# A change to a kernel

A Trainium2 kernel in raw Bass. Each change is traced through the code before it is run; then its result is given, and at the end why.

## The inputs

From the reference program:

~~~python
D_MODEL = 1024
BATCH = 1
SEQ = 256
DEPTH = 1
GRID_W = 64
CTX_LEN = 256
RMS_EPS = 1e-6
N_MOD = 6
NA_HEADS = 8
NA_HEAD_DIM = 64
NA_WIDTH = NA_HEADS * NA_HEAD_DIM
WIN_ROWS = 8
WIN_COLS = 16
NA_QCB = 16
NA_KCB = 32
HG_HEADS = 4
HG_DK = 128
HG_DV = 128
HG_KEY_WIDTH = HG_HEADS * HG_DK
HG_WIDTH = HG_HEADS * HG_DV
HG_CHUNK = 64
GQA_Q_HEADS = 8
GQA_KV_HEADS = 2
GQA_HEAD_DIM = 64
GQA_Q_WIDTH = GQA_Q_HEADS * GQA_HEAD_DIM
GQA_KV_WIDTH = GQA_KV_HEADS * GQA_HEAD_DIM
GQA_BLOCK = 128
ROPE_THETA = 10000.0
N_BRANCHES = 3
BRANCH_W = 512
N_GROUPS = 4
EXPERTS_PER_GROUP = 4
N_EXPERTS = N_GROUPS * EXPERTS_PER_GROUP
TOP_K = 2
EXPERT_HIDDEN = 512
IN_SPLITS = (NA_WIDTH, NA_WIDTH, NA_WIDTH,
             HG_KEY_WIDTH, HG_KEY_WIDTH, HG_KEY_WIDTH, HG_WIDTH, HG_WIDTH,
             GQA_Q_WIDTH, GQA_KV_WIDTH, GQA_KV_WIDTH,
             D_MODEL, D_MODEL, D_MODEL)
kernel_name = 'hybrid_na_hgrn2_gqa_hmoe_dit'
_drawn_inputs = setup_inputs
def setup_inputs(seed: int = 0) -> dict:
    key = jax.random.key(seed)
    ks = iter(jax.random.split(key, 32))
    d = D_MODEL
    def nrm(shape, s):
        return jax.random.normal(next(ks), shape, jnp.float32) * s
    return {
        'x': nrm((BATCH, SEQ, d), 1.0),
        'c': nrm((BATCH, d), 1.0),
        'ctx': nrm((BATCH, CTX_LEN, d), 1.0),
        'c_ctx': nrm((d,), 1.0),
        'w_ada': nrm((DEPTH, d, N_MOD * d), 0.5 * d ** -0.5),
        'b_ada': nrm((DEPTH, N_MOD * d), 0.02),
        'g_mix': 1.0 + nrm((DEPTH, d), 0.1),
        'g_ffn': 1.0 + nrm((DEPTH, d), 0.1),
        'w_in': nrm((DEPTH, d, IN_COLS), d ** -0.5),
        'na_rpb': nrm((DEPTH, NA_HEADS, 2 * WIN_ROWS - 1, 2 * WIN_COLS - 1), 0.1),
        'hg_lb_logits': nrm((DEPTH, 2, HG_KEY_WIDTH), 1.0),
        'hg_norm_g': 1.0 + nrm((DEPTH, HG_DV), 0.1),
        'gqa_qnorm_g': 1.0 + nrm((DEPTH, GQA_HEAD_DIM), 0.1),
        'gqa_knorm_g': 1.0 + nrm((DEPTH, GQA_HEAD_DIM), 0.1),
        'w_branch': nrm((DEPTH, N_BRANCHES, BRANCH_W, d), BRANCH_W ** -0.5),
        'w_out': nrm((DEPTH, d, d), d ** -0.5),
        'w_group_router': nrm((DEPTH, d, N_GROUPS), d ** -0.5),
        'b_group_router': nrm((DEPTH, N_GROUPS), 0.01),
        'w_expert_router': nrm((DEPTH, d, N_EXPERTS), d ** -0.5),
        'b_expert_router': nrm((DEPTH, N_EXPERTS), 0.01),
        'w_exp_gate': nrm((DEPTH, N_EXPERTS, d, EXPERT_HIDDEN), d ** -0.5),
        'w_exp_up': nrm((DEPTH, N_EXPERTS, d, EXPERT_HIDDEN), d ** -0.5),
        'w_exp_down': nrm((DEPTH, N_EXPERTS, EXPERT_HIDDEN, d), EXPERT_HIDDEN ** -0.5),
        'g_final': 1.0 + nrm((d,), 0.1),
    }
def setup_inputs(seed=0):
    import zlib
    import numpy as np
    out = dict(_drawn_inputs(seed))
    spreads = {}
    factors = {'b_ada': 3.642,
     'g_mix': 2.972,
     'na_rpb': 8.0,
     'hg_norm_g': 4.031,
     'gqa_qnorm_g': 8.0,
     'gqa_knorm_g': 8.0,
     'b_group_router': 53.874,
     'b_expert_router': 64.0,
     'g_ffn': 4.481}
    for name, (base, spread) in spreads.items():
        noise = np.random.default_rng([zlib.crc32(name.encode()), seed]).standard_normal(out[name].shape)
        drawn = base * np.exp(spread * noise) if base else spread * noise
        out[name] = jnp.asarray(drawn.astype(out[name].dtype))
    for name, factor in factors.items():
        out[name] = (out[name] * factor).astype(out[name].dtype)
    return out
~~~

## The kernel

This version passes the check below. Parts that the changes do not touch are left out, as marked.

~~~python
import numpy as np
import concourse.bass as bass
from concourse import mybir
from concourse.alu_op_type import AluOpType as ALU
from contextlib import ExitStack
F32 = mybir.dt.float32
I32 = mybir.dt.int32
I8 = mybir.dt.int8
U32 = mybir.dt.uint32
ACT = mybir.ActivationFunctionType
AX = mybir.AxisListType
P = 128
D = 1024
KD = D // P
L = 256
# ... lines 16 to 19 left out
HD = 64
NH = 8
HGH = 4
# ... lines 23 to 37 left out
FRONT = ["ff", "fb", "hq", "hg", "hi", "nk", "nq", "nv", "gq", "gkv"]
FRONT += [f"gate{i}" for i in range(6)]
FRONT += ["br0", "br1", "br2", "out0", "out1"]
FSLOTS = 3
SLOTS = 10
SLOT = 4096
RING_SLOTS = (3, 4, 5, 6, 7, 0, 9, 8, 1, 2)
LAP = 2 * len(RING_SLOTS) + 3
# ... lines 46 to 49 left out
SLOT_OF = [n % FSLOTS for n in range(len(FRONT))]
USES = [len([n for n in range(1, len(FRONT)) if SLOT_OF[n] == s]) for s in range(FSLOTS)]
MIXES = 4
# ... lines 53 to 60 stand in the diff
    else:
        n = 2
    return [(name, i, "dve" if name[:2] in ("br", "ou") else "act") for i in range(n)]
FILLS = [f for g in FRONT if g[:3] != "out" for f in group_fills(g)]
# ... lines 65 to 84 stand in the diff
FILLER_AT = {i: [] for i in range(STEPS)}
for _i, _n in enumerate(FILLER):
    FILLER_AT[_i * STEPS // len(FILLER)].append(_n)
G_STEP = [i for i in range(STEPS) if fill_no("gkv", 1) in FILLER_AT[i]][0]
GATE_FILLS = fill_no("gate5", 1)
LEVELS = 8
# ... lines 91 to 101 left out
def shared_no(name, i=0):
    return SHARED.index((name, i))
def build(nc, d):
    ctx = ExitStack()
    with ctx:
        TOTAL = 56470
# ... lines 108 to 113 stand in the diff
        route_bank = (banks[7], banks[6])
        def at(start, *dims):
            n = int(np.prod(dims))
            v = sb[:, start:start + n]
            if len(dims) == 2:
                v = v.rearrange("p (a b) -> p a b", b=dims[1])
            if len(dims) == 3:
                v = v.rearrange("p (a b c) -> p a b c", b=dims[1], c=dims[2])
            return v
        slot = [at(i * SLOT, SLOT) for i in range(9)]
        A0 = FSLOTS * SLOT
        na_k = at(A0, 4, 2 * L)
# ... lines 126 to 131 stand in the diff
        probs = at(A0 + 9216, 2, 512)
        probsT = at(A0 + 8192, 2, 512)
        ada_mix = [at(o, KD, 512) for o in (A0, A0 + SLOT, A0 + 2 * SLOT)]
        gkv = at(A0 + 11264, 4, 256)
        B0 = A0 + 3 * SLOT
        hT = at(B0, KD, 2 * L)
        F0 = B0 + 4096
        T_lat = at(F0, 8, L)
        forget = at(F0, 2, 8, L)
# ... lines 141 to 146 stand in the diff
        o_sb, o_tmp = at(F0, 4, L), at(F0 + 1024, 4, L)
        b_rows = at(F0, 2, 512)
        C0 = F0 + 8192
# ... lines 150 to 152 left out
        v_hg = at(C0 + 2048, 4, 512)
        x_nat = at(C0 + 2048, NT, D)
        ada_rows = at(C0 + 2048, 2, 512)
        AT = at(C0 + 4096, 4, 512)
# ... lines 157 to 159 left out
        g_sq = at(C0 + 4096, 1536)
# ... lines 161 to 170 left out
        na_q = at(C0 + 9216, 4, L)
# ... lines 172 to 177 stand in the diff
        S_now = [at(C0 + 12288 + 256 * i, NT, P) for i in range(2)]
# ... lines 179 to 190 left out
        def sm(name):
            o, dims = SM[name]
            return small[:, o:o + int(np.prod(dims))] if len(dims) == 1 else at(E0 + o, *dims)
# ... lines 194 to 205 left out
        lb_e, lb_p = keep(8), keep(8)
        warm = keep(1)
        g_ms = keep(24)
        nmax = keep(32)
        sums = keep(32)
# ... lines 211 to 231 left out
        ada_part = [spare[:, i, :] for i in range(2)]
# ... lines 233 to 248 left out
        def sem(name):
            return ctx.enter_context(nc.semaphore(name))
        x_in = [sem(f"x_in{i}") for i in range(4)]
        mix_in, ff_in = [sem(f"mix_in{i}") for i in range(MIXES)], [sem(f"ff_in{i}") for i in range(4)]
        first_in = sem("first_small_in")
        mix_ready, mix_out = sem("mix_ready"), sem("mix_out")
# ... lines 255 to 257 left out
        w_in_ = [sem(f"weights_in{i}") for i in range(FSLOTS)]
        place_in = [sem(f"place_in{i}") for i in range(LAP)]
# ... lines 260 to 276 stand in the diff
        sig_gates = sem("sig_gates")
# ... lines 278 to 302 left out
        part_sum, fin_bias_ready, fin_root, fin_rec = [sem(n) for n in ("part_sum", "fin_bias_ready", "fin_root", "fin_rec")]
# ... lines 304 to 314 stand in the diff
            first, n = u % LAP, 512 * len(b)
            if first < 2 * len(RING_SLOTS):
                start = 2048 * (first % 2) + 512 * b[0]
                return slot[RING_SLOTS[first // 2]][:, start:start + n]
# ... lines 319 to 332 left out
        def _(sp):
# ... lines 334 to 356 left out
            for g in range(MIXES):
                sp.dma_start(ada_mix[g].rearrange("p a b -> p (a b)"), d["ada_mix"][g, :, :]).then_inc(mix_in[g], 16)
                cols = slice(1024 * g, 1024 * g + 1024)
                sp.dma_start(slot[0][:, cols], d["front_w"][0, :, cols]).then_inc(ff_in[g], 16)
# ... lines 361 to 363 left out
            for n, name in enumerate(FRONT):
                if name == "ff":
                    continue
                if earlier(n):
                    sp.wait_ge(fill_ready, multiplied(FRONT[earlier(n)[-1]]))
# ... lines 369 to 376 left out
                if name == "out0":
                    load_both(3)
                    sp.wait_ge(routes_ready, 1)
                    sp.wait_ge(gqa_ready, 1)
# ... lines 381 to 385 left out
                s = SLOT_OF[n]
                sp.dma_start(slot[s][:, 0:cols], d["front_w"][n, :, 0:cols]).then_inc(w_in_[s], 16)
                if name == "hq":
                    sp.wait_ge(ones_set, 1)
# ... lines 390 to 402 stand in the diff
                    sp.dma_start(row5.rearrange("p (a b) -> p a b", a=2), d["b_rows"][:, 2:4, :]).then_inc(row5_in, 16)
                    sp.dma_start(x_nat, d["x_nat"]).then_inc(xnat_in, 16)
            sp.wait_ge(out_by["dve"], 4)
            load_unit(9)
            sp.wait_ge(fill_ready, multiplied("br2"))
            load_both(5)
            load_both(6)
            sp.wait_ge(out_by["dve"], 12)
            load_both(7)
            sp.wait_ge(fill_ready, multiplied("out0"))
# ... lines 413 to 444 left out
        def _(pool):
            steps = [0]
            def link(ins):
                steps[0] += 1
                ins.then_inc(p_step, 1)
                pool.wait_ge(p_step, steps[0])
            pool.wait_ge(small_in, 16)
            for c_, s_, g in ((qcos, qsin, "gqn"), (kcos, ksin, "gkn")):
                gn = sm(g).unsqueeze(1).broadcast_to([P, NT, HD])
                gs = sm(g + "_swapped").unsqueeze(1).broadcast_to([P, NT, HD])
# ... lines 455 to 462 stand in the diff
                    pool.wait_ge(xy_ready, LEVELS + 2)
                if q == 4 * PARTS:
                    pool.wait_ge(shared_out, shared_no("kc", 3) + 1)
                w = ada_part[q % 2].rearrange("p (k c) -> p k c", k=PART_K)
# ... lines 467 to 472 left out
                ins.then_inc(ada_part_used, 1)
                pool.wait_ge(ada_part_used, q + 1)
                if q % PARTS == PARTS - 1:
                    pool.sem_inc(ada_summed, 1)
            pool.wait_ge(g_tab, 1)
            pool.wait_ge(g_rec, 1)
# ... lines 479 to 519 left out
        def _(act):
            act.dma_start(cvec, d["cvec"]).then_inc(c_in, 16)
            act.dma_start(small[:, 0:SMALL_FIRST], d["small_w"][:, 0:SMALL_FIRST]).then_inc(first_in, 16)
            for k in range(0, KD, 2):
                act.wait_ge(x_in[k // 2], 16)
                act.activation(sq[:, k, :], hT[:, k, :], ACT.Square).then_inc(sq_by["act"], 1)
# ... lines 526 to 531 left out
            act.activation(rstd_row, pv_bank[:, :], ACT.Sqrt, bias=sm("eps"), scale=1.0 / D).then_inc(rms_root, 1)
            for g in range(MIXES):
                act.wait_ge(mix_ready, g + 1)
# ... lines 535 to 542 stand in the diff
                ps = banks[BANK_OF[n]]
                act.wait_ge(fill_ready, n + 1)
                two = ps[:, :].rearrange("p (a b) -> p a b", a=2)
                done = out_by["act"]
                if name in ("ff", "fb"):
                    act.activation(forget[:, :, 4 * (name == "fb") + i, :], two, ACT.Sigmoid).then_inc(done, 1)
                elif name in ("hq", "hg"):
# ... lines 550 to 565 stand in the diff
                    act.activation(gkv[:, 2 * i:2 * i + 2, :], two, ACT.Copy).then_inc(done, 1)
                elif name[:4] == "gate":
                    c = 4 * int(name[4:]) + 2 * i
                    if c == 0:
                        act.wait_ge(shared_out, shared_no("s0", 1) + 1)
                    act.activation(gates[:, c:c + 2, :], two, ACT.Copy).then_inc(done, 1)
            def level_keys(v):
                m = 1 << (v - 1)
# ... lines 574 to 591 stand in the diff
                               shared[shared_no("osq", i) % 2][:, :].rearrange("p (a b) -> p a b", a=2),
                               ACT.Sqrt, bias=sm("eps"), scale=1.0 / P).then_inc(shared_out, 1)
            for i in range(STEPS):
                for e in range(2):
# ... lines 596 to 598 left out
                    act.activation(probs[:, e, :], score[e][:, :], ACT.Exp, bias=nmax[:, 2 * i + e:2 * i + e + 1],
                                   accum_out=sums[:, 2 * i + e:2 * i + e + 1]).then_inc(exp_ready, 1)
# ... lines 601 to 608 stand in the diff
                               ACT.Sigmoid).then_inc(sig_gates, 1)
            act.activation(stat[:, 4:5], sm("eps"), ACT.Sqrt)
            for t in range(NT):
                for i in range(2):
# ... lines 613 to 622 left out
                    if i == 0:
                        act.activation(x1_bias[:, t:t + 1], x1_part[:, u:u + 1], ACT.Identity, bias=sm("eps"),
                                       scale=1.0 / D).then_inc(x1_bias_ready, 1)
                act.wait_ge(x1_bias_ready, t + 1)
                act.activation(stat[:, t:t + 1], x1_part[:, u:u + 1], ACT.Sqrt, bias=x1_bias[:, t:t + 1],
                               scale=1.0 / D).then_inc(x1_root, 1)
            act.wait_ge(x1_rec, NT)
            act.wait_ge(xT_ready, 2 * NT + 1)
            act.activation(x_nat[:, 1, :], x_nat[:, 1, :], ACT.Copy, scale=x1_inv[:, 1:2]).then_inc(xn_ready, 1)
            act.wait_ge(gexp_in, 1)
            act.activation(r_eg, r_eg, ACT.Exp).then_inc(gexp_out, 1)
            act.wait_ge(gexp_in, 2)
            act.activation(r_d, r_d, ACT.Exp).then_inc(gexp_out, 1)
            def pair(n):
                act.wait_ge(gate_ready, n + 1)
                act.wait_ge(he_ready, n)
                act.activation(sl, banks[2][:, :], ACT.Silu).then_inc(silu_ready, 1)
# ... lines 640 to 662 left out
            for t in range(NT):
# ... lines 664 to 667 left out
                act.activation(stat[:, 2 + t:3 + t], fin_part[:, NT + t:NT + t + 1], ACT.Sqrt, bias=fin_bias[:, t:t + 1],
                               scale=1.0 / D).then_inc(fin_root, 1)
# ... lines 670 to 677 left out
        def _(pe):
            def take_slot(n):
                pe.wait_ge(w_in_[SLOT_OF[n]], 16 * len([m for m in earlier(n) + [n] if m]))
            def lhs(w, k, c, width=512):
                return w[:, k * width + c:k * width + c + P]
            def fill(n, ks=range(KD)):
                name, i, _ = FILLS[n]
                ps = banks[BANK_OF[n]]
# ... lines 686 to 696 stand in the diff
                    for c in range(2):
# ... lines 698 to 704 stand in the diff
                elif name == "gkv":
                    for c in range(2):
                        for k in range(KD):
                            t = 2 * i + c
                            ins = pe.matmul(ps[:, c * 256:(c + 1) * 256], hT[:, k, t * P:(t + 1) * P],
                                            w[:, k * 256:(k + 1) * 256], start=(k == 0), stop=(k == KD - 1))
                elif name[:2] == "br":
                    b = int(name[2])
                    src = (aT, bT, cT)[b]
                    for c in range(2):
                        for k in range(4):
                            ins = pe.matmul(ps[:, c * L:(c + 1) * L], lhs(w, k, (2 * i + c) * P, D), src[:, k, :],
                                            start=(k == 0), stop=(k == 3))
                elif name[:3] == "out":
                    for k in ks:
                        if name == "out0" and i == 0 and k % 2 == 0:
                            pe.wait_ge(out_by["dve"], 8 + k // 2 + 1)
                        ins = pe.matmul(ps[:, :], yT[:, k, i * P:(i + 1) * P], w[:, k * 512:(k + 1) * 512],
                                        start=(k == 0), stop=(k == KD - 1))
# ... lines 724 to 729 stand in the diff
                return shared[n % 2]
            def level(v):
                pe.wait_ge(xy_ready, v + 1)
                pe.wait_ge(k_level_ready, v)
                for t in range(NT):
                    ps = take_shared(shared_no(f"lev{v}", t))
                    for h in range(HGH):
                        o = h * L + t * P
                        if v == 0:
                            kk, qq = k_both[:, h, t * P:(t + 1) * P], QR[:, h, t * P:(t + 1) * P]
                        else:
                            kk = k_level[:, h, t * P:(t + 1) * P]
                            qq = two_halves(A0 + 7168 + HALF + o, HALF, 1 << (v - 1), P)
                        ins = pe.matmul(ps[:, h * P:(h + 1) * P], kk, qq, start=True, stop=True)
                    ins.then_inc(shared_ready, 1)
            def across():
                pe.wait_ge(xy_ready, LEVELS + 1)
# ... lines 747 to 753 left out
            def ctx_keys(parts):
                pe.wait_ge(kc_ready, 1)
                for q in parts:
# ... lines 757 to 759 left out
                        ins = pe.transpose(ps[:, h * P:(h + 1) * P], Kc[:, dr * 4 + h, t * P:(t + 1) * P], ident)
# ... lines 761 to 767 stand in the diff
                        for t in range(NT):
                            ins = pe.matmul(ps[:, h * P:(h + 1) * P], kc_tile(dr, t, h), v_hg[:, NT + t, h * P:(h + 1) * P],
# ... lines 770 to 774 left out
            def outputs():
                pe.wait_ge(xy_ready, LEVELS + 2)
# ... lines 777 to 796 left out
            def turn_gqa_queries():
                pe.wait_ge(gqa_ready, 1)
                for i in range(2):
                    ps = take_shared(shared_no("gqT", i))
                    for r in range(2):
                        for t in range(NT):
                            src = gq[:, t, (2 * i + r) * P:(2 * i + r + 1) * P]
# ... lines 804 to 810 left out
            def ada_turn(g):
                pe.wait_ge(ada_summed, POOLED.index(g) + 1)
                ps = take_shared(shared_no("ada", g))
                src = ada_place(g)
# ... lines 815 to 829 left out
            def turn_probs(i):
                for e in range(2):
# ... lines 832 to 834 left out
                        ins = pe.transpose(ps[:, c * P:(c + 1) * P], probs[:, e, c * P:(c + 1) * P], ident)
# ... lines 836 to 841 stand in the diff
                for j in range(4):
                    for e in range(2):
                        v = na_v[:, j, (2 * c + e) * HD:(2 * c + e + 1) * HD] if kind == "na" else \
                            gkv[:, j, P + e * HD:P + (e + 1) * HD]
# ... lines 846 to 848 left out
            def mix(g):
                pe.wait_ge(mix_in[g], 16)
                if g > 1:
                    pe.wait_ge(mix_out, g - 1)
# ... lines 853 to 857 left out
            def mix_turn(g):
                pe.wait_ge(mix_out, g + 1)
# ... lines 860 to 879 left out
            for k in range(KD):
                g = k // MIX_K
                pe.wait_ge(h_ready, k + 1)
                if k % 2 == 0:
                    pe.wait_ge(ff_in[k // 2], 16)
                for i in range(4):
# ... lines 886 to 893 left out
                    if k == KD - 1:
                        ins.then_inc(fill_ready, 1)
            pe.wait_ge(small_in, 16)
            for n in range(4, fill_no("hg", 1)):
                fill(n)
# ... lines 899 to 920 stand in the diff
                scores(i)
# ... lines 922 to 1152 left out
        def _(dve):
            steps = [0]
            def link(ins):
                steps[0] += 1
                ins.then_inc(v_step, 1)
                dve.wait_ge(v_step, steps[0])
# ... lines 1159 to 1168 left out
            def add_ada(g):
                n = shared_no("ada", g)
                ps = shared_wait(n)
                if g in ROW_GROUPS:
# ... lines 1173 to 1175 left out
                    dst = row2[:, 512 * r:512 * r + 512]
                    dve.tensor_tensor(dst, ps[:, :], b_rows[:, r, :], ALU.add).then_inc(shared_out, 1)
                else:
                    parts, dst = ps[:, :].rearrange("p (c q) -> p c q", c=4), mod[:, 4 * g:4 * g + 4, 0]
                    dve.tensor_reduce(dst, parts, AX.X, ALU.add).then_inc(shared_out, 1)
            b_ada = sm("b_ada")
            dve.wait_ge(first_in, 16)
            for g in range(MIXES):
# ... lines 1184 to 1189 left out
                dve.sem_inc(shared_out, 1)
                both = mod[:, 0:2 * KD, :].rearrange("p (a b) s -> p a b s", a=2)[:, :, ks, :]
                bias = b_ada[:, 0:2 * KD].rearrange("p (a b) -> p a b", a=2)[:, :, ks].unsqueeze(3).broadcast_to([P, 2, MIX_K, 2])
# ... lines 1193 to 1196 left out
                for k in range(KD)[ks]:
                    for s in range(2):
                        ins = dve.tensor_scalar(hT[:, k, s * L:(s + 1) * L], hT[:, k, s * L:(s + 1) * L],
                                                A_mix[:, k, s:s + 1], mod[:, k, s:s + 1], ALU.mult, ALU.add)
# ... lines 1201 to 1208 stand in the diff
            link(dve.tensor_scalar(span, lower, -1.0, 1.0, ALU.mult, ALU.add))
            for dr in range(2):
                name = ("ff", "fb")[dr]
                for h in range(HGH):
                    j = dr * 4 + h
                    dve.wait_ge(out_by["act"], emptied(fill_no(name, h))[1])
# ... lines 1215 to 1221 left out
                for h in range(HGH):
                    j = dr * 4 + h
                    dst = kcn[:, j, :]
# ... lines 1225 to 1234 left out
            dve.sem_inc(kc_ready, 1)
            dve.tensor_tensor(k_both, Y[:, 0:4, :], X[:, 4:8, :], ALU.add)
            dve.wait_ge(out_by["act"], emptied(fill_no("hq", 1))[1])
            dve.tensor_tensor(QR, QR, sig_q, ALU.mult).then_inc(silu_hg, 1)
            dve.wait_ge(silu_hg, 1)
# ... lines 1240 to 1247 left out
            dve.tensor_tensor(bT, bT, sig_g, ALU.mult).then_inc(silu_hg, 1)
            def products(v):
                for t in range(NT):
                    n = shared_no(f"lev{v}", t)
                    ps = shared_wait(n)[:, :].rearrange("p (h t) -> p h t", h=HGH)
                    dst = AT[:, t, :].rearrange("p (h t) -> p h t", h=HGH)
                    if v == 0:
                        m = ident.unsqueeze(1).broadcast_to([P, HGH, P])
                        dve.tensor_tensor(dst, ps, m, ALU.mult).then_inc(shared_out, 1)
                    else:
                        m = masks[:, v - 1, :].unsqueeze(1).broadcast_to([P, HGH, P])
                        dve.wait_ge(shared_out, n - 1)
                        dve.copy_predicated(dst, m, ps).then_inc(shared_out, 1)
            def join(v):
# ... lines 1262 to 1267 left out
                left = pairs[:, :, 0:1].broadcast_to([P, nb, m])
                right = pairs[:, :, 1:2].broadcast_to([P, nb, m])
                dve.tensor_tensor(xv[:, :, 1, :], xv[:, :, 1, :], left, ALU.mult)
                ins = dve.tensor_tensor(yv[:, :, 0, :], yv[:, :, 0, :], right, ALU.mult)
                if v < LEVELS:
                    ins.then_inc(xy_ready, 1)
                    dve.tensor_tensor(T_of[v], pairs[:, :, 0], pairs[:, :, 1], ALU.mult).then_inc(v_step, 1)
# ... lines 1275 to 1278 left out
            T_of = [at(F0, 2048)]
            for v in range(1, LEVELS):
# ... lines 1281 to 1286 stand in the diff
                products(v)
# ... lines 1288 to 1293 stand in the diff
                shared_copy(shared_no("lev8", dr), AT[:, NT + dr, :])
            dve.wait_ge(v_step, steps[0])
            dve.wait_ge(xy_ready, LEVELS + 1)
# ... lines 1297 to 1302 stand in the diff
                dve.reciprocal(half, half).then_inc(o_rec, 1)
# ... lines 1304 to 1312 left out
            def gqa_squares():
                wait_emptied(dve, fill_no("gkv", 1))
                q = gq.rearrange("p t n -> p (t n)")
# ... lines 1316 to 1324 stand in the diff
                kind, t, c = UNITS[i]
                if i == 0:
                    dve.wait_ge(bias_in, 16)
                for e in range(2):
# ... lines 1329 to 1335 left out
                    dve.tensor_reduce(nmax[:, u:u + 1], s[:, :], AX.X, ALU.max, negate=True).then_inc(max_ready, 1)
# ... lines 1337 to 1342 left out
            def values_out(k):
                dve.wait_ge(pv_ready, 4 * (k + 1))
                dst = (aT if k < 2 else cT)[:, :, (k % 2) * P:(k % 2 + 1) * P]
                dve.tensor_copy(dst, pv_bank[:, :].rearrange("p (c q) -> p c q", c=4)).then_inc(pv_out, 1)
# ... lines 1347 to 1652 left out
def level_masks():
    i = np.arange(P)
    out = np.zeros((P, LEVELS - 1, P), np.int8)
    for v in range(LEVELS - 1):
        m = 1 << v
        same = (i[:, None] // (2 * m)) == (i[None, :] // (2 * m))
        right = (i // m) % 2 == 1
# ... lines 1660 to 1751 left out
~~~

## The check

Each version is built for the chip and then run in the instruction-level simulator with its race detector on. The run must end, and the outputs must be finite and agree with the reference within bounds. A version can fail by a data race, a semaphore race, a deadlock, NaN or inf, wrong values, a read of memory that it has not written, or a refusal by the build. The simulator fills memory that was never written with NaN and refuses most reads of bytes that still belong to an earlier tile. The race detector takes semaphore waits and drains, with what follows from them, as order. Queue order serves between TensorE's matmuls and transposes, except in the row-tile case below; on another engine it does not order a compute instruction's write after an earlier compute instruction's read, whatever the distance. It also counts as data races, when nothing orders them, two engines on one PSUM bank and 32-partition quadrant, reads included; two matmuls from different row tiles of one tiling mode into one bank and quadrant; and two Pool instructions in which different Q7 cores both read or both write the same 16 partitions, the cores being counted from each operand's start partition. A wait on an engine's compute instruction covers its earlier compute instructions. Most reads of SBUF or PSUM bytes last written under another tensor's name are refused, padding included.

## Change 1, to the kernel above

~~~diff
--- before.py
+++ after.py
@@ -53,8 +53,18 @@
 MIX_K = KD // MIXES
 def earlier(n):
     return [m for m in range(n) if SLOT_OF[m] == SLOT_OF[n]]
+SEVEN = ("hi", "nk", "nv")
+PRODUCTS = 6
+def product_no(name, last):
+    return PRODUCTS * SEVEN.index(name) + last
+def sums_no(name, last):
+    return 7 * SEVEN.index(name) + last
+def operand_no(name, last):
+    return 1 + 4 * SEVEN.index(name) + last
 def group_fills(name):
-    if name in ("ff", "fb", "hi", "nk", "nv"):
+    if name in SEVEN:
+        return [(name, 0, "sums")]
+    if name in ("ff", "fb"):
         n = 4
     elif name[:2] in ("br",):
         n = 4
@@ -65,20 +75,21 @@
 FILLS += [(f"out{i}", t, "dve") for t in range(NT) for i in range(2)]
 PBANKS = 3
 WARM = (7, 4, 1, 3)
-BANK_OF = [7 if f[:2] == ("ff", 3) else n % PBANKS for n, f in enumerate(FILLS)]
+BANK_OF = [{("ff", 3): 7, ("nq", 0): 0, ("nq", 1): 2}.get(f[:2], n % PBANKS) for n, f in enumerate(FILLS)]
 ROW_GROUPS = (4, 5, 10, 11)
 POOLED = (6, 7, 8, 9, 4, 5, 10, 11)
 LOOP_SUMS = 6
 PARTS = 4
 PART_K = KD // PARTS
-PARTS_AFTER = ("hq", "hg", "hi", "nk", "nq", "nv", "gq", "gkv")
+PARTS_BEHIND = {name: range(4 * i, 4 * i + 4) for i, name in enumerate(("hq", "hg", "hi", "nk", "nq", "nv"))}
+PARTS_BEHIND["gq"], PARTS_BEHIND["gate0"] = range(24, 26), range(26, 32)
 def fill_no(name, i=0):
     return [f[:2] for f in FILLS].index((name, i))
 def multiplied(name):
     return max(n for n, f in enumerate(FILLS) if f[0] == name) + 1
 def emptied(n):
     who = FILLS[n][2]
-    return who, sum(f[2] == who for f in FILLS[:n + 1])
+    return who, (7 if who == "sums" else 1) * sum(f[2] == who for f in FILLS[:n + 1])
 UNITS = [(k, t, c) for k in ("na", "gq") for t in range(NT) for c in range(4)]
 STEPS = len(UNITS)
 FILLER = [n for n in range(fill_no("gq"), fill_no("br0"))]
@@ -108,6 +119,7 @@
         sb = ctx.enter_context(nc.sbuf_tensor("sb", [P, TOTAL], F32))
         banks = [ctx.enter_context(nc.psum_tensor(f"bank{i}", [P, 512], F32)) for i in range(8)]
         proj = banks[0:3]
+        part_bank = {2: banks[5], 6: banks[2], 7: banks[6], 5: banks[7]}
         shared = banks[3:5]
         score = banks[5:7]
         pv_bank = banks[7]
@@ -126,6 +138,7 @@
         na_v = at(A0 + 2048, 4, 512)
         sig_q, sig_g = at(A0 + 2048, 4, L), at(A0 + 3072, 4, L)
         na_bias = at(A0 + 4096, NH, RB * GRID)
+        x_sums = [at(A0 + 4096 + 1024 * i, 4, L) for i in range(3)]
         Y = at(A0 + 7168, 8, L)
         X = at(A0 + 9216, 8, L)
         HALF = HGH * L
@@ -141,6 +154,8 @@
         ada_mix.append(at(F0, KD, 512))
         sq = at(F0 + SLOT, KD, 512)
         F_ctx = at(F0 + 2048, 8, L)
+        w_sums = {"hi": [at(A0 + 1024 * i, 4, L) for i in range(2)]}
+        w_sums["nk"] = w_sums["nv"] = [at(F0 + 2048 + 1024 * i, 4, L) for i in range(2)]
         Kc = at(F0 + 4096, 8, L)
         kcn = at(F0 + 6144, 8, L)
         gates = at(F0 + 2048, 3 * KD, L)
@@ -172,6 +187,7 @@
         aT = na_q
         slot.append(at(C0 + 8192, SLOT))
         gq = at(C0 + 10240, NT, 512)
+        x_sums.append(at(C0 + 10240, 4, L))
         gqT = at(C0 + 11264, 4, L)
         cT = gqT
         gkT = at(C0 + 12288, 512)
@@ -260,17 +276,19 @@
         pass_in = [sem(f"pass_in{m}") for m in range(3)]
         ada_in, ada_part_used, ada_summed = [sem("ada_in0"), sem("ada_in1")], sem("ada_part_used"), sem("ada_summed")
         fill_ready = sem("fill_ready")
-        out_by = {"act": sem("fill_out_act"), "dve": sem("fill_out_dve")}
+        out_by = {"act": sem("fill_out_act"), "dve": sem("fill_out_dve"), "sums": sem("fill_out_sums")}
         shared_ready, shared_out = sem("shared_ready"), sem("shared_out")
         rms_ready, rms_root, c_ready = sem("rms_ready"), sem("rms_root"), sem("c_ready")
         h_ready = sem("h_ready")
+        sums_ready = sem("operand_sums_ready")
+        part_ready, part_copied = sem("part_products_ready"), sem("part_products_copied")
         ones_set = sem("ones_set")
-        lb_in, lb_ready = sem("lb_in"), sem("lb_ready")
+        for_root, rooted = sem("for_table_function"), sem("table_function_done")
         silu_hg = sem("silu_hg")
         kc_ready = sem("kc_ready")
         xy_ready, k_level_ready = sem("xy_ready"), sem("k_level_ready")
         o_sq, o_rec, b_ready = sem("o_sq"), sem("o_rec"), sem("b_ready")
-        g_sum, g_root, g_rec, gqa_ready = sem("g_sum"), sem("g_root"), sem("g_rec"), sem("gqa_ready")
+        g_rec, gqa_ready = sem("g_rec"), sem("gqa_ready")
         g_tab = sem("g_tab")
         scores_ready, max_ready, exp_ready = sem("scores_ready"), sem("max_ready"), sem("exp_ready")
         norm_ready, pv_ready, pv_out = sem("norm_ready"), sem("pv_ready"), sem("pv_out")
@@ -304,11 +322,24 @@
         later_passes = sem("later_passes")
         xg_ready, stored = sem("xg_ready_pool"), sem("stored")
         fin_by = {"act": sem("fin_ready_act"), "dve": sem("fin_ready_dve")}
-        v_step, p_step, a_step = sem("vector_step"), sem("pool_step"), sem("scalar_step")
+        v_step, p_step = sem("vector_step"), sem("pool_step")
         block = ctx.enter_context(nc.Block())
         def wait_emptied(eng, n):
             who, count_ = emptied(n)
             eng.wait_ge(out_by[who], count_)
+        def w_part(name, fh, kh):
+            w = slot[SLOT_OF[FRONT.index(name)]].rearrange("p (k f) -> p k f", f=512)
+            return w[:, 4 * kh:4 * kh + 4, 256 * fh:256 * fh + 256]
+        def x_part(kh, th):
+            return hT[:, 4 * kh:4 * kh + 4, L * th:L * th + L]
+        def out_part(name, fh, th):
+            if name == "nk":
+                return na_k[:, 2 * fh:2 * fh + 2, L * th:L * th + L]
+            return (v_hg if name == "hi" else na_v)[:, 2 * th:2 * th + 2, 256 * fh:256 * fh + 256]
+        def product_bank(name, m):
+            if m in part_bank:
+                return part_bank[m]
+            return banks[(m == 4) != (name != "hi")]
         def ada_place(g):
             return ada_sum[g]
         def blocks_of(u, b):
@@ -390,13 +421,13 @@
                     for q in range(2 * NT):
                         sp.dma_start(d["y_rows"][q * P:q * P + P, :].rearrange("p (a b) -> p a b", b=256),
                                      zeros.unsqueeze(1).broadcast_to([P, 4, 256])).then_inc(rows_cleared, 16)
-                if name == "nq":
+                if name == "gkv":
+                    sp.wait_ge(part_ready, product_no("nv", 6))
                     sp.dma_start(na_bias, d["na_bias"]).then_inc(bias_in, 16)
-                if name in PARTS_AFTER:
-                    for q in range(PARTS * PARTS_AFTER.index(name), PARTS * PARTS_AFTER.index(name) + PARTS):
-                        if q > 1:
-                            sp.wait_ge(ada_part_used, q - 1)
-                        sp.dma_start(ada_part[q % 2], d["ada_w"][q, :, :]).then_inc(ada_in[q % 2], 16)
+                for q in PARTS_BEHIND.get(name, ()):
+                    if q > 1:
+                        sp.wait_ge(ada_part_used, q - 1)
+                    sp.dma_start(ada_part[q % 2], d["ada_w"][q, :, :]).then_inc(ada_in[q % 2], 16)
                 if name == "gate2":
                     sp.wait_ge(b_ready, 1)
                     sp.dma_start(b_rows, d["b_rows"][:, 0:2, :]).then_inc(brow_in, 16)
@@ -455,8 +486,43 @@
                 pool.tensor_tensor(c_, sm("cos"), gn, ALU.mult)
                 last = pool.tensor_tensor(s_, sm("sin"), gs, ALU.mult)
             last.then_inc(g_tab, 1)
+            pool.wait_ge(h_ready, KD)
+            link(pool.tensor_tensor(x_sums[0], x_part(0, 1), x_part(0, 0), ALU.subtract))
+            link(pool.tensor_tensor(x_sums[1], x_part(1, 1), x_sums[0], ALU.subtract))
+            pool.tensor_tensor(x_sums[2], x_part(1, 0), x_sums[1], ALU.subtract)
+            pool.tensor_tensor(x_sums[3], x_part(1, 1), x_part(0, 1), ALU.subtract).then_inc(sums_ready, 1)
+            def weight_sums(name):
+                s = w_sums[name]
+                g = FRONT.index(name)
+                pool.wait_ge(w_in_[SLOT_OF[g]], 16 * len([m for m in earlier(g) + [g] if m]))
+                if name == "nk":
+                    pool.wait_ge(kc_ready, 1)
+                if name == "nv":
+                    pool.wait_ge(fill_ready, multiplied("nk"))
+                pool.tensor_tensor(s[0], w_part(name, 1, 0), w_part(name, 1, 1), ALU.add).then_inc(sums_ready, 1)
+                pool.wait_ge(sums_ready, operand_no(name, 1))
+                pool.tensor_tensor(s[1], s[0], w_part(name, 0, 0), ALU.subtract).then_inc(sums_ready, 1)
+                pool.tensor_tensor(w_part(name, 1, 0), w_part(name, 0, 0), w_part(name, 1, 0), ALU.subtract)\
+                    .then_inc(sums_ready, 1)
+            def last_weight_sum(name):
+                pool.wait_ge(part_ready, product_no(name, 3))
+                pool.wait_ge(sums_ready, operand_no(name, 3))
+                pool.tensor_tensor(w_part(name, 0, 1), w_part(name, 0, 1), w_sums[name][1], ALU.subtract)\
+                    .then_inc(sums_ready, 1)
             pool.wait_ge(c_ready, 1)
             for q in range(PARTS * len(POOLED)):
+                if q == 9:
+                    weight_sums("hi")
+                if q == 12:
+                    last_weight_sum("hi")
+                if q == 14:
+                    weight_sums("nk")
+                if q == 16:
+                    last_weight_sum("nk")
+                if q == 20:
+                    weight_sums("nv")
+                if q == 24:
+                    last_weight_sum("nv")
                 g, k0 = POOLED[q // PARTS], q % PARTS * PART_K
                 pool.wait_ge(ada_in[q % 2], 16 * (q // 2 + 1))
                 if q == LOOP_SUMS * PARTS:
@@ -535,8 +601,8 @@
                 if g > 1:
                     act.wait_ge(shared_ready, shared_no("mix", g - 2) + 1)
                 act.activation(ada_rows[:, g % 2, :], score[g % 2][:, :], ACT.Copy).then_inc(mix_out, 1)
-            act.wait_ge(lb_in, 1)
-            act.activation(lb_e, lb_e, ACT.Exp).then_inc(lb_ready, 1)
+            act.wait_ge(for_root, 1)
+            act.activation(lb_e, lb_e, ACT.Exp).then_inc(rooted, 1)
             def fill(n):
                 name, i, who = FILLS[n]
                 assert who == "act"
@@ -550,16 +616,8 @@
                     raw, sig = (QR, sig_q) if name == "hq" else (bT, sig_g)
                     act.activation(raw[:, 2 * i:2 * i + 2, :], two, ACT.Copy)
                     act.activation(sig[:, 2 * i:2 * i + 2, :], two, ACT.Sigmoid).then_inc(done, 1)
-                elif name == "hi":
-                    act.activation(v_hg[:, i, :], ps[:, :], ACT.Copy).then_inc(done, 1)
-                elif name == "nk":
-                    act.activation(na_k[:, i, :], ps[:, :], ACT.Copy).then_inc(done, 1)
                 elif name == "nq":
                     act.activation(na_q[:, 2 * i:2 * i + 2, :], two, ACT.Copy, scale=QSCALE).then_inc(done, 1)
-                elif name == "nv":
-                    if i == 0:
-                        act.wait_ge(silu_hg, 2)
-                    act.activation(na_v[:, i, :], ps[:, :], ACT.Copy).then_inc(done, 1)
                 elif name == "gq":
                     act.activation(gq[:, i, :], ps[:, :], ACT.Copy).then_inc(done, 1)
                 elif name == "gkv":
@@ -574,18 +632,27 @@
                 act.wait_ge(xy_ready, v + 1)
                 dst = k_level.rearrange("p h l -> p (h l)").rearrange("p (b s m) -> p b s m", s=2, m=m)
                 act.activation(dst, two_halves(A0 + 7168, 3 * HALF, m, HALF), ACT.Copy).then_inc(k_level_ready, 1)
+            def copy_first(name):
+                act.wait_ge(part_ready, product_no(name, 1))
+                if name == "nv":
+                    act.wait_ge(silu_hg, 2)
+                act.activation(out_part(name, 0, 0), product_bank(name, 1)[:, :].rearrange("p (a b) -> p a b", a=2),
+                               ACT.Copy).then_inc(part_copied, 1)
             for n in range(fill_no("hi")):
                 fill(n)
             level_keys(1)
             for v in range(LEVELS):
                 if 0 < v < LEVELS - 1:
                     level_keys(v + 1)
-                fill(fill_no("hi", v) if v < 4 else fill_no("nk", v - 4))
-            for n in range(fill_no("nq"), fill_no("nv", 2) + 1):
-                fill(n)
+                if v == 1:
+                    copy_first("hi")
+                if v == 4:
+                    copy_first("nk")
+            fill(fill_no("nq", 0))
+            fill(fill_no("nq", 1))
+            copy_first("nv")
             act.wait_ge(shared_out, shared_no("o", 1) + 1)
             act.activation(o_tmp, o_sb, ACT.Square).then_inc(o_sq, 1)
-            fill(fill_no("nv", 3))
             for i in range(2):
                 act.wait_ge(shared_ready, shared_no("osq", i) + 1)
                 act.activation(o_tmp[:, 2 * i:2 * i + 2, :],
@@ -601,8 +668,8 @@
                 for n in FILLER_AT[i]:
                     fill(n)
                 if i == G_STEP:
-                    act.wait_ge(g_sum, 1)
-                    act.activation(g_ms, g_ms, ACT.Sqrt, bias=sm("eps"), scale=1.0 / HD).then_inc(g_root, 1)
+                    act.wait_ge(for_root, 2)
+                    act.activation(g_ms, g_ms, ACT.Sqrt, bias=sm("eps"), scale=1.0 / HD).then_inc(rooted, 1)
             act.wait_ge(out_by["act"], emptied(GATE_FILLS)[1])
             for b in range(3):
                 act.activation(gates[:, b * KD:(b + 1) * KD, :], gates[:, b * KD:(b + 1) * KD, :],
@@ -686,11 +753,15 @@
                 before = [m for m in range(n) if BANK_OF[m] == BANK_OF[n]]
                 if before and ks[0] == 0:
                     wait_emptied(pe, before[-1])
+                if name == "nq":
+                    pe.wait_ge(out_by["sums"], sums_no("nk", 4))
+                if name == "gq":
+                    wait_emptied(pe, fill_no("nv"))
                 g = FRONT.index(name)
                 w = slot[SLOT_OF[g]]
                 if i == 0:
                     take_slot(g)
-                if name in ("fb", "nk"):
+                if name == "fb":
                     for k in range(KD):
                         ins = pe.matmul(ps[:, :], lhs(w, k, i * P), hT[:, k, :], start=(k == 0), stop=(k == KD - 1))
                 elif name in ("hq", "hg", "nq") or name[:4] == "gate":
@@ -698,7 +769,7 @@
                         for k in range(KD):
                             ins = pe.matmul(ps[:, c * L:(c + 1) * L], lhs(w, k, (2 * i + c) * P), hT[:, k, 0:L],
                                             start=(k == 0), stop=(k == KD - 1))
-                elif name in ("hi", "nv", "gq"):
+                elif name == "gq":
                     for k in range(KD):
                         ins = pe.matmul(ps[:, :], hT[:, k, i * P:(i + 1) * P], w[:, k * 512:(k + 1) * 512],
                                         start=(k == 0), stop=(k == KD - 1))
@@ -724,6 +795,45 @@
                 if ks[-1] < KD - 1:
                     return
                 ins.then_inc(fill_ready, 1)
+            def part_product(name, m, w, x):
+                for c in range(2):
+                    o = product_bank(name, m)[:, c * L:(c + 1) * L]
+                    for k in range(4):
+                        own = slice(c * P, (c + 1) * P)
+                        left, right = (w[:, k, own], x[:, k, :]) if name == "nk" else (x[:, k, own], w[:, k, :])
+                        ins = pe.matmul(o, left, right, start=(k == 0), stop=(k == 3))
+                ins.then_inc(fill_ready if m == 3 else part_ready, 1)
+            def first(name):
+                take_slot(FRONT.index(name))
+                if name == "hi":
+                    wait_emptied(pe, fill_no("hg", 1))
+                    pe.wait_ge(mix_out, MIXES)
+                if name == "nk":
+                    pe.wait_ge(out_by["sums"], sums_no("hi", 4))
+                if name == "nv":
+                    wait_emptied(pe, fill_no("nk"))
+                part_product(name, 1, w_part(name, 0, 0), x_part(0, 0))
+            def fourth(name):
+                pe.wait_ge(sums_ready, 1)
+                if name == "nk":
+                    wait_emptied(pe, fill_no("hi"))
+                if name == "nv":
+                    wait_emptied(pe, fill_no("nq", 1))
+                part_product(name, 4, w_part(name, 1, 1), x_sums[2])
+            def second(name):
+                part_product(name, 2, w_part(name, 0, 1), x_part(1, 0))
+            def sixth(name):
+                pe.wait_ge(sums_ready, operand_no(name, 2))
+                part_product(name, 6, w_sums[name][1], x_sums[1])
+            def seventh(name):
+                pe.wait_ge(sums_ready, operand_no(name, 3))
+                part_product(name, 7, w_part(name, 1, 0), x_sums[3])
+            def fifth(name):
+                part_product(name, 5, w_sums[name][0], x_sums[0])
+            def third(name):
+                pe.wait_ge(sums_ready, operand_no(name, 4))
+                pe.wait_ge(part_copied, SEVEN.index(name) + 1)
+                part_product(name, 3, w_part(name, 0, 1), x_part(1, 1))
             def take_shared(n):
                 if n >= 2:
                     pe.wait_ge(shared_out, n - 1)
@@ -761,7 +871,7 @@
                     ins.then_inc(shared_ready, 1)
             def ctx_state():
                 pe.wait_ge(shared_out, shared_no("kc", 3) + 1)
-                wait_emptied(pe, fill_no("hi", 3))
+                wait_emptied(pe, fill_no("hi"))
                 for dr in range(2):
                     ps = take_shared(shared_no("s0", dr))
                     for h in range(HGH):
@@ -836,6 +946,8 @@
                     ins.then_inc(shared_ready, 1)
             def values(i):
                 kind, t, c = UNITS[i]
+                if i == 0:
+                    wait_emptied(pe, fill_no("nv"))
                 pe.wait_ge(shared_out, shared_no("pT", 2 * i + 1) + 1)
                 if i >= 4 and c == 0:
                     pe.wait_ge(pv_out, i // 4)
@@ -899,22 +1011,43 @@
             ctx_keys((0, 1))
             fill(fill_no("hg", 1))
             ctx_keys((2, 3))
-            for v in range(4):
-                level(v)
-                fill(fill_no("hi", v))
-            for v in range(4, 8):
-                level(v)
-                fill(fill_no("nk", v - 4))
+            level(0)
+            first("hi")
+            fourth("hi")
+            level(1)
+            second("hi")
+            sixth("hi")
+            level(2)
+            seventh("hi")
+            fifth("hi")
+            level(3)
+            third("hi")
+            first("nk")
+            level(4)
+            fourth("nk")
+            second("nk")
+            level(5)
+            sixth("nk")
+            seventh("nk")
+            level(6)
+            fifth("nk")
+            third("nk")
+            level(7)
+            fill(fill_no("nq", 0))
             ctx_state()
-            fill(fill_no("nq", 0))
+            fill(fill_no("nq", 1))
             across()
-            fill(fill_no("nq", 1))
-            fill(fill_no("nv", 0))
+            first("nv")
+            fourth("nv")
+            second("nv")
             outputs()
-            for n in range(fill_no("nv", 1), fill_no("nv", 3) + 1):
-                fill(n)
+            sixth("nv")
+            seventh("nv")
+            fifth("nv")
+            third("nv")
             square_sums()
-            wait_emptied(pe, fill_no("nv", 3))
+            wait_emptied(pe, fill_no("nq", 1))
+            pe.wait_ge(out_by["sums"], sums_no("nv", 3))
             for i in range(STEPS):
                 if i == 2 * 4:
                     pe.wait_ge(shared_out, shared_no("gkT") + 1)
@@ -1201,8 +1334,8 @@
                     ins.then_inc(h_ready, 1)
             dve.wait_ge(small_in, 16)
             lg = sm("lb")
-            dve.tensor_tensor(lb_e, lg, lg, ALU.subtract).then_inc(lb_in, 1)
-            dve.wait_ge(lb_ready, 1)
+            dve.tensor_tensor(lb_e, lg, lg, ALU.subtract).then_inc(for_root, 1)
+            dve.wait_ge(rooted, 1)
             link(dve.reciprocal(lb_p, lb_e))
             link(dve.tensor_tensor(lb_p, lb_e, lb_p, ALU.mult))
             link(dve.tensor_tensor(lower, lb_p, lb_p, ALU.subtract))
@@ -1281,6 +1414,28 @@
                 size = 2048 >> v
                 T_of.append(at(C0 if v % 2 else F0, size))
             T_of.append(at(C0, 2048 >> LEVELS))
+            out_sums = out_by["sums"]
+            def add_product(name, step, m, at_product, dst, src):
+                if m == 3:
+                    dve.wait_ge(fill_ready, multiplied(name))
+                else:
+                    dve.wait_ge(part_ready, product_no(name, at_product))
+                if step > 1:
+                    dve.wait_ge(out_sums, sums_no(name, step - 1))
+                ps = product_bank(name, m)[:, :].rearrange("p (a b) -> p a b", a=2)
+                dve.tensor_tensor(out_part(name, *dst), ps, out_part(name, *src), ALU.add).then_inc(out_sums, 1)
+            def sums_of_first(name):
+                dve.wait_ge(part_copied, SEVEN.index(name) + 1)
+                add_product(name, 1, 6, 4, (0, 1), (0, 0))
+                add_product(name, 2, 2, 3, (0, 0), (0, 0))
+            def sums_of_seventh(name):
+                add_product(name, 3, 7, 5, (1, 1), (0, 1))
+                add_product(name, 4, 4, 2, (1, 0), (1, 1))
+            def sums_of_fifth(name):
+                add_product(name, 5, 5, 6, (1, 1), (1, 1))
+                add_product(name, 6, 5, 6, (0, 1), (0, 1))
+            def sum_of_third(name):
+                add_product(name, 7, 3, 7, (0, 1), (0, 1))
             dve.wait_ge(masks_in, 16)
             products(0)
             for v in range(1, LEVELS):
@@ -1288,6 +1443,19 @@
                 dve.wait_ge(v_step, steps[0])
                 dve.wait_ge(xy_ready, v + 1)
                 join(v)
+                if v == 2:
+                    sums_of_first("hi")
+                    sums_of_seventh("hi")
+                if v == 3:
+                    sums_of_fifth("hi")
+                    sum_of_third("hi")
+                if v == 5:
+                    sums_of_first("nk")
+                if v == 6:
+                    sums_of_seventh("nk")
+                    sums_of_fifth("nk")
+                if v == LEVELS - 1:
+                    sum_of_third("nk")
             for q in range(2):
                 shared_copy(shared_no("s0", q), S0[:, 4 * q:4 * q + 4, :].rearrange("p a b -> p (a b)"))
             for dr in range(2):
@@ -1297,6 +1465,10 @@
             join(LEVELS)
             for q in range(2):
                 shared_copy(shared_no("o", q), o_sb[:, 2 * q:2 * q + 2, :].rearrange("p a b -> p (a b)"))
+            sums_of_first("nv")
+            sums_of_seventh("nv")
+            sums_of_fifth("nv")
+            sum_of_third("nv")
             def o_reciprocal(i):
                 dve.wait_ge(shared_out, shared_no("osq", i) + 1)
                 half = o_tmp[:, 2 * i:2 * i + 2, :]
@@ -1316,9 +1488,9 @@
                 dve.tensor_tensor(g_sq[:, 0:1024], q, q, ALU.mult)
                 k = gkv[:, :, 0:P]
                 link(dve.tensor_tensor(g_sq[:, 1024:1536].rearrange("p (a b) -> p a b", b=P), k, k, ALU.mult))
-                dve.tensor_reduce(g_ms, g_sq.rearrange("p (a b) -> p a b", b=HD), AX.X, ALU.add).then_inc(g_sum, 1)
+                dve.tensor_reduce(g_ms, g_sq.rearrange("p (a b) -> p a b", b=HD), AX.X, ALU.add).then_inc(for_root, 1)
             def gqa_norms():
-                dve.wait_ge(g_root, 1)
+                dve.wait_ge(rooted, 2)
                 link(dve.reciprocal(g_ms, g_ms))
                 dve.tensor_scalar(g_ms[:, 0:16], g_ms[:, 0:16], QSCALE, None, ALU.mult).then_inc(g_rec, 1)
             def maxima(i):
~~~

### Trace

1. Hunks in order.
- Group tables: hi, nk, nv become one "sums" fill each; `product_no`, `sums_no`, `operand_no` count new semaphores.
- `BANK_OF`: nq0 goes to bank 0, nq1 to bank 2. `PARTS_BEHIND` re-spreads the ada DMAs.
- Buffers: `part_bank`, `x_sums` (A0+4096..7168 and C0+10240), `w_sums` (A0..A0+2048 for hi, F0+2048..4096 for nk/nv).
- Semaphores: `sums_ready`, `part_ready`, `part_copied`, `out_by["sums"]`, merged `for_root`/`rooted`; five removed.
- SP: `na_bias` moves to gkv behind `part_ready`. Pool: operand sums. ACT: `copy_first` replaces the copies. PE: seven half-size products, new waits. DVE: seven sums.

2. Algebra. Let A be the weight quarters (fh,kh) and B the token quarters (kh,th). `s[0]`=A10+A11, `s[1]`=s0−A00, w(1,0) becomes A00−A10, w(0,1) becomes A01−s1. `x_sums`: T1=B01−B00, T2=B11−T1, B10−T2 (the negative of the usual fourth), B11−B01. DVE steps: (0,1)=P1+P6; (0,0)=P1+P2; (1,1)=(0,1)+P7; (1,0)=(1,1)+P4; (1,1)+=P5; (0,1)+=P5; (0,1)+=P3. With the negated operand, adding P4 is right. All four quarters match Winograd's form.

3. Shapes. For hi/nv, `left` is 128 tokens of x and `right` 256 features, so the bank reads [token, c, 256], matching `[:, 2*th:2*th+2, 256*fh:...]`. For nk, `left` is 128 features, matching `na_k[:, 2*fh:2*fh+2, L*th:...]`. Each DVE add has one PSUM and one SBUF input, and each write is fp32 in SBUF. Pool touches only SBUF, from partition 0.

4. Counts. PE issue order is 1,4,2,6,7,5, then 3 on `fill_ready`. `add_product` uses positions 6→4, 2→3, 7→5, 4→2, 5→6: all agree. `operand_no(name,1..4)` is s0, s1, S3, S4, after the one x increment: hi 2..5, nk 6..9, nv 10..13. `fill_ready` reaches 13 with hi, 14 nk, 15/16 nq, 17 nv; PE issues them in that order.

5. Can in-place weight rewriting hit a reader? S3 overwrites w(1,0), whose earlier reader is s0; `pool.wait_ge(sums_ready, operand_no(name, 1))` orders it. S4 overwrites w(0,1) after `product_no(name, 3)`, which is P2, its PE reader. PE's P3 then waits for operand 4. Reloading these slots waits for the group's `fill_ready`, after P3, so Pool's accesses are covered too.

6. Banks. hi: P1/P3 bank 0, P4 bank 1; nk and nv: P1/P3 bank 1, P4 bank 0; P2, P6, P7, P5 use 5, 2, 6, 7. First hi waits for hg1 emptied and `mix_out` MIXES, clearing 0,1,2,7 and the score banks. P3 waits `part_copied`. nk P1 waits hi step 4 (P4 left bank 1; P6, P2, P7 also read); nk P4 waits all seven, freeing 0 and 7. nq0 in bank 0 waits nk step 4, which also covers P6 in bank 2 for nq1. nv P1 waits nk's 14 sums; nv P4 waits nq1 emptied, covering banks 0 and 2. Every reuse is separated.

7. Leaving nv: the scores wait `sums_no("nv", 3)`, after which banks 5 and 6 are read. Bank 7 is taken by `values(0)`, which waits all 21. gq fills wait 21 too, covering banks 0, 1, 2.

8. Is `w_sums["hi"]` over `na_k` safe? `na_k` is first written by ACT after nk P1, which PE issues after hi P3; P3 waited for S4, Pool's last read of s1. Closed. The nk sums overwrite `F_ctx`; `pool.wait_ge(kc_ready, 1)` follows DVE's context-key work. The printed `sem_inc` stands behind partly omitted lines, so its exact predecessor is unseen; PE already takes `kc_ready` as Kc's completion. The nv sums wait for nk's `fill_ready`, and that P3 waited on Pool's read of the old s1, so the write after read is ordered without relying on the queue. Gates arrive only after gate matmuls, later still.

9. `x_sums`: written after `h_ready` KD, so the mix weights at A0+4096 are consumed. `link` separates the chained subtractions; the last increment covers the third. `na_bias` overwrites them after `product_no("nv", 6)`: P5 is the last reader. gq overwrites C0+10240 only after its own matmuls, behind P7. Names placed in omitted lines near C0+10240 cannot be checked.

10. na_v overlaps `sig_q`/`sig_g`. ACT waits `silu_hg` 2; DVE's first add waits `part_copied` 3, so its writes follow its own earlier reads. Steps chain on `out_sums`.

11. Deadlock, early. Pool at q=9 needs hi weights, issued before parts 8..11. At q=12 it needs hi P2: PE issues that after level(1), which needs ACT keys. DVE at v=2 needs P6, P2, P7, P4; PE issues those before level(3), and join(2) has already been issued. At v=3 it needs P5 and P3, the latter after S4. No loop.

12. Middle and last. At v=5 DVE needs nk P6, after level(5). ACT's `copy_first("nk")` sits after level_keys(5), which needs join(4): already done. At v=6 it needs P5, after level(6). At v=7 it needs P3, after S4 at Pool q=16, placed before that trip's waits. nv: Pool q=20 needs nk's fill; S4 at q=24 precedes the `xy_ready` wait. SP stalled at gkv holds no part below 26; part 24 and 25 come behind gq. gate0 carries 26..31 after nv P3, which needs only q=23 finished. The chain ends.

13. `for_root` and `rooted` each have one incrementing engine, in the order DVE lb, DVE g, with ACT answering 1 then 2. No wait is met by a foreign increment. Semaphores grow by one net; the full total cannot be formed.

14. Weighing. No printed line leaves a fault. Riskiest access is Pool writing `w_sums["nk"]` over the forget gates, closed by `pool.wait_ge(kc_ready, 1)`; the omitted neighbours of C0+10240 are the residual doubt, then rounding. The forecast is that the version will pass.

Verdict before the run: it passes the check (chance of passing: 77 in 100).

### Result

The version passed the check. It also gave the right result on a Trainium2 chip.

## Why change 1 passed

A near version failed with a data race:

~~~text
PsumBankConflict: PSUM bank conflict (core 0): PE WRITE(bank0) and the earlier DVE READ(bank0) both use PSUM bank 0, partitions 0-31, and nothing orders them: the earlier instruction is DVE instruction #133 and engine PE is only synchronized with DVE instructions through #130.
Prior Instruction I-3902 : DVE TensorTensor wait:S[fill_out_sums]>=10 out=[dt.float32@sb_set+13312:[[56470, 128], [512, 2], [1, 256]]] in=[dt.float32@bank0_set:[[512, 128], [1, 512]], dt.float32@sb_set+13568:[[56470, 128], [512, 2], [1, 256]]] op=AluOpType.add  update:S[fill_out_sums]++1
[cut]
~~~

From that version to this one (the hunks that bear on the fault; 5 others are left out):

~~~diff
--- before.py
+++ after.py
@@ -754,6 +754,8 @@
                 if before and ks[0] == 0:
                     wait_emptied(pe, before[-1])
-                if (name, i) in (("nq", 1), ("gq", 0), ("gq", 1)):
-                    wait_emptied(pe, fill_no("nk" if name == "nq" else "nv"))
+                if name == "nq":
+                    pe.wait_ge(out_by["sums"], sums_no("nk", 4))
+                if name == "gq":
+                    wait_emptied(pe, fill_no("nv"))
                 g = FRONT.index(name)
                 w = slot[SLOT_OF[g]]
~~~

The version holds where banks pass between products and fills, most narrowly bank 0 going from nk's fourth product to the fill nq 0. `product_bank("nk", 4)` is `banks[0]`, and `BANK_OF` puts nq 0 there too. The keeping line, in `fill`, is `pe.wait_ge(out_by["sums"], sums_no("nk", 4))`: count 7 + 4 = 11, met only after nk's step 4 has read the bank.

In the near version nq 0 waited only through `before[-1]`, the hi fill, so for 7 sums; the extra wait named nq 1, gq 0 and gq 1, but not nq 0. The message fits exactly. The DVE instruction waits for 10 = 7 + 3 and writes 13312 = 12288 + 1024 from 13568, so it is nk's `add_product(name, 4, 4, 2, (1, 0), (1, 1))`, reading bank 0. PE was synchronized only through #130, likely the `xy_ready` increment of `join(6)` that level 7 waits for. The PE writer is not named; it is likely nq 0.

The deciding rule, from the message and the PSUM page of the Trainium skill: two engines on one bank and quadrant need an order, a PE write against a DVE read included.

The trace in hindsight. Step 6 decided it: "nq0 in bank 0 waits nk step 4", recounted as 11 sums, is exactly the order whose absence failed the near version. Step 14 named a different riskiest access, the nk weight sums over the forget gates; no run tests that one alone. Recounted and right: product positions 4, 3, 5, 2, 6 in step 4, fill counts 13, 14, 15/16 and 17, and the net one semaphore of step 13.

Steps 8 and 9 rest partly on left-out lines, as they say. The pass settles, for the simulator, the doubts about neighbours of C0+10240, the work before `kc_ready`, and rounding; the chip run separately gave the right result.

To carry over. When a change moves partial products into PSUM banks that later fills reuse, check for each bank that the next PE writer is ordered after the last access to that bank by each other engine (here DVE's adds and ACT's copies); the count of the bank's previous entry in the fill table may not cover it.
